# A change to a kernel

A Trainium2 kernel in raw Bass. Each change is traced through the code before it is run; then its result is given, and at the end why.

## The inputs

From the reference program:

~~~python
D_MODEL = 2048
BATCH = 1
SEQ = 512
DEPTH = 1
DEC_BATCH = 8
DEC_SEQ = 1
PAST_LEN = 4096
PAGE_SIZE = 128
D_MIX = D_MODEL
LRU_WIDTH = D_MIX // 2
LRU_HEADS = 8
LRU_BLOCK = LRU_WIDTH // LRU_HEADS
LRU_C = 8.0
CONV_W = 4
GDN_HEADS = 8
GDN_DK = 128
GDN_DV = (D_MIX - LRU_WIDTH) // GDN_HEADS
GDN_QK_WIDTH = GDN_HEADS * GDN_DK
GDN_V_WIDTH = GDN_HEADS * GDN_DV
GDN_CONV_DIM = 2 * GDN_QK_WIDTH + GDN_V_WIDTH
GDN_CHUNK = 64
IN_COLS = 2 * LRU_WIDTH + GDN_CONV_DIM + GDN_V_WIDTH + 2 * GDN_HEADS
N_MEM = 256
XA_HEADS = 4
XA_HEAD_DIM = D_MODEL // XA_HEADS
XA_WIDTH = XA_HEADS * XA_HEAD_DIM
D_FF = -(-8 * D_MODEL // (3 * 256)) * 256
EPS = 1e-6
kernel_name = 'hymba_rglru_gdn_memxattn_decoder_step'
F32 = jnp.float32
~~~

The reference program's inputs, by name, type and shape:

~~~text
x_prompt: float32 [1, 512, 2048]
x_sample: float32 [8, 1, 2048]
mem_prompt: float32 [1, 256, 2048]
state_lru_conv: float32 [1, 8, 3, 1024]
state_lru_h: float32 [1, 8, 1024]
state_gdn_conv: float32 [1, 8, 3, 3072]
state_gdn_S: float32 [1, 8, 8, 128, 128]
cache_mem_k: float32 [1, 8, 256, 4, 512]
cache_mem_v: float32 [1, 8, 256, 4, 512]
norm_mix_pre: float32 [1, 2048]
norm_mix_post: float32 [1, 2048]
w_in: float32 [1, 2048, 6160]
lru_conv_w: float32 [1, 4, 1024]
lru_conv_b: float32 [1, 1024]
lru_gate_x_w: float32 [1, 8, 128, 128]
lru_gate_x_b: float32 [1, 1024]
lru_gate_a_w: float32 [1, 8, 128, 128]
lru_gate_a_b: float32 [1, 1024]
lru_lambda: float32 [1, 1024]
gdn_conv_w: float32 [1, 4, 3072]
gdn_A_log: float32 [1, 8]
gdn_dt_bias: float32 [1, 8]
gdn_norm_w: float32 [1, 128]
w_out: float32 [1, 2048, 2048]
norm_xa_pre: float32 [1, 2048]
norm_xa_post: float32 [1, 2048]
norm_mem: float32 [1, 2048]
xa_wq: float32 [1, 2048, 2048]
xa_wk: float32 [1, 2048, 2048]
xa_wv: float32 [1, 2048, 2048]
xa_wo: float32 [1, 2048, 2048]
norm_ffn_pre: float32 [1, 2048]
norm_ffn_post: float32 [1, 2048]
ffn_w_gate: float32 [1, 2048, 5632]
ffn_w_up: float32 [1, 2048, 5632]
ffn_w_down: float32 [1, 5632, 2048]
~~~

## The kernel

This version passes the check below. Parts that the changes do not touch are left out, as marked.

~~~python
from contextlib import ExitStack
import itertools
import concourse.bass as bass
from concourse import mybir
from concourse.alu_op_type import AluOpType as ALU
ACT = mybir.ActivationFunctionType
AX_X = mybir.AxisListType.X
F32 = mybir.dt.float32
F32R = mybir.dt.float32r
P = 128
EPS = 1e-6
KS = 4
COLS = 256
RAW = 4
SPLIT = 2
class Gemm:
    def __init__(self, name, sources, iters, blocks, slabs, chunks, high, low, memory=False):
        self.name, self.sources, self.iters, self.blocks, self.slabs = name, sources, iters, blocks, slabs
# ... lines 19 to 24 left out
    def slab(self, it, jj):
        return it * (self.blocks * self.slabs) + (self.slab0 + jj)
    def block(self, it, j):
        return it * self.blocks + (self.block0 + j)
    def loads(self, it, jj):
        return it * (self.blocks * self.slabs // RAW) + ((self.slab0 + jj) // RAW + 1)
    def acc(self, j):
        return (self.block0 + j) % 2
def loop(engine, first, end, body):
    if end - first == 1:
        body(first)
    elif end > first:
        with engine.Fori(first, end) as i:
            body(i)
def build(nc, i, o):
    D = i["w_out"].shape[2]
    SEQ = i["x_prompt"].shape[1]
    B = i["x_sample"].shape[0]
    T = SEQ + B
    HALF = T // 2
    NC = D // P
# ... lines 46 to 52 left out
    MT = M // P
# ... lines 54 to 60 left out
    assert D % 1024 == 0 and T % 4 == 0 and HALF <= 512 and M == COLS and H == LC == TT * 2
# ... lines 62 to 69 left out
    with ExitStack() as ctx:
# ... lines 71 to 75 left out
        SEQUENCES = {
            "scalar": [("sp_exp", 2), ("beta", 1), ("gates", LC),
                       ("l2_squares", 2 * H), ("l2_root", 1), ("lru_tanh", 1), ("lru_sqrt", 1), ("s_bg_wide", 1), ("s_root", 1), ("gc_exps", 3), ("o_root", 1), ("mixed_high", 4), ("x_turns_taken", XT),
                       ("qs_rows", 4), ("k_t", NC // 2), ("s_exp", 1), ("os_rows", 1), ("s_o_high", 1), ("y_copied", XT + 3)],
# ... lines 80 to 84 left out
            "tensor": [("small_turned", 4), ("edge_turned", CC // 4), ("bg_turned", 1), ("gates_ready", LC), ("l2_summed", 2 * H),
                       ("l2_wide", 2 * H), ("s_wide_ready", 1), ("s_qk_ready", 1), ("s_wS", 1), ("s_rows_ready", 1),
                       ("s_o_summed", 1), ("s_outer", NB), ("gc_summed", 1), ("h_turned", 2), ("o_turned", H), ("x_turned", XT), ("qs_turned", 4), ("k_t_turned", NC // 2),
                       ("s_turned", 1), ("s_probs_turned", 1), ("s_valued", B * MT), ("os_turned", 1),
                       ("y_turned", XT + 3)],
            "pool": [("gated_x", 1), ("lru_out", 1), ("eye_b", 2)],
# ... lines 91 to 93 left out
        def after(name, count):
            return sem(name), IN_SEQUENCE[name][1] + count
        def sem(name):
            name = IN_SEQUENCE.get(name, (name, 0))[0]
            if name not in sems:
                sems[name] = ctx.enter_context(nc.semaphore(name))
            return sems[name]
# ... lines 101 to 108 left out
        CONV = (nc.sbuf_base + 31) // 32 * 32
# ... lines 110 to 123 left out
        w_raw = at("w_raw", [P, RAW, KS, COLS], F32, W0)
        w_high = at("w_high", [P, SPLIT, KS, COLS], F32R, W0 + RAW * SLAB)
        w_low = at("w_low", [P, SPLIT, KS, COLS], F32R, W0 + (RAW + SPLIT) * SLAB)
# ... lines 127 to 130 left out
        x_rows = at("x_rows", [P, TT, D], F32, H1)
        mem_rows = at("mem_rows", [P, MT, D], F32, M0)
        xs_rows = at("xs_rows", [P, D], F32, M0)
        kv_out = at("kv_out", [P, 2, MT, 2 * COLS], F32, M0 + D * 4)
        assert 2 * MT * 2 * COLS <= D
        norm_mem_row = at("norm_mem_row", [P, D], F32, M0 + 2 * D * 4)
        norm_x_row = at("norm_x_row", [P, D], F32, M0 + 3 * D * 4)
        squares_out = at("squares_out", [P, D], F32, XH)
# ... lines 139 to 172 left out
        S = [more(f"S{g}", [P, HG, P]) for g in range(2)]
# ... lines 174 to 190 left out
        SPW = LC + (TT + 1) * H
        sp = [more(f"softplus{k}", [P, SPW]) for k in range(6)]
# ... lines 193 to 206 left out
        assert BH * P * 4 <= (RAW + 2 * SPLIT) * SLAB
# ... lines 208 to 254 left out
        X_IN = W0 + (RAW + 2 * SPLIT) * SLAB
# ... lines 256 to 262 left out
        y_rows = at("y_rows", [P, TT, D], F32, SET)
        ys_rows = at("ys_rows", [P, D], F32, SET + KP * SLOT)
# ... lines 265 to 268 left out
        x_rows2 = at("x_rows2", [P, TT, D], F32, H1)
        xs_rows2 = at("xs_rows2", [P, D], F32, XL)
        XH_ = i["cache_mem_k"].shape[3]
        DC = D // XH_ // P
        SCALE = float(D // XH_) ** -0.5
        q_t = at("q_t", [P, NC, T], F32, M0)
        k_t = at("k_t", [P, NC, M], F32, H1)
        kv_rows = at("kv_rows", [P, MT, D], F32, H1 + NC * M * 4)
        top[0] = H0
        cache = more("cache", [P, 3, D])
        probs_t = more("probs_t", [P, MT, SEQ])
        probs = more("probs", [P, TT, M])
        s_scores = more("s_scores", [P, MT, B * XH_])
        eye_b = more("eye_b", [P, B, B])
        assert top[0] <= H1
        top[0] = CONV
        q_wide0 = more("q_wide0", [P, D])
        spread = more("spread", [P, MT, B, XH_, B])
        stats = more("stats", [P, 3, TT * XH_])
        s_stats = more("s_stats", [P, 4])
        assert top[0] <= arena0
        q_wide = [q_wide0[:], cache[:, 2, :]]
        s_probs = at("s_probs", [P, M], F32, CONV)
        qs_rows = at("qs_rows", [P, D], F32, CONV)
        os_rows = at("os_rows", [P, D], F32, H0)
        x_mid = nc.dram_tensor("x_mid", (P, NC * T), F32, kind="Internal").ap()
        q_mid = nc.dram_tensor("q_mid", (B, D), F32, kind="Internal").ap()
        ps = ctx.enter_context(nc.psum_tensor("ps", [P, 8, 512], F32))
        def cols(w, it, j, blocks, col0, k0, kn, width=COLS):
            rows = w[0].rearrange("(k p) n -> p k n", p=P)
            return rows[:, k0:k0 + kn, bass.ds(it * (blocks * width) + (col0 + j * width), width)]
        def plain(w, blocks, col0):
            def sources(it, j, s):
                return [(slice(0, COLS), cols(w, it, j, blocks, col0, s * KS, KS))]
# ... lines 303 to 312 left out
        SL = NC // KS
        g_wk = Gemm("wk", wide(i["xa_wk"]), D // COLS // 4, 2, 2 * SL, NC, mem_high, mem_low, memory=True)
        g_wv = Gemm("wv", wide(i["xa_wv"]), D // COLS // 4, 2, 2 * SL, NC, mem_high, mem_low, memory=True)
# ... lines 316 to 320 left out
        DB = D // COLS
        g_out = Gemm("out", plain(i["w_out"], 2, 0), DB // 2, 2, SL, NC, x_high, x_low)
        g_q = Gemm("q", plain(i["xa_wq"], 2, 0), DB // 2, 2, SL, NC, x_high, x_low)
        g_o = Gemm("o", plain(i["xa_wo"], 2, 0), DB // 2, 2, SL, NC, x_high, x_low)
        gemms = [g_wk, g_wv, g_lx, g_ly, g_qkv, g_z, g_bg, g_out, g_q, g_o]
        slab = block = 0
        for g in gemms:
            g.slab0, g.block0 = slab, block
            slab += g.iters * g.blocks * g.slabs
            block += g.iters * g.blocks
            assert g.slab0 % RAW == 0 and (g.blocks * g.slabs % RAW == 0) and (g.iters == 1 or g.blocks % 2 == 0)
        first_gemm, last_gemm = gemms[0], gemms[-1]
# ... lines 333 to 398 left out
        assert max(SCALE_AT) < g_wk.iters * g_wk.blocks * g_wk.slabs
        x_order = [*range(TT // 2, TT), *range(TT // 2), TT]
        assert NC * M * 4 == TT // 2 * D * 4
# ... lines 402 to 421 left out
        def gemm_convolved(engine, split, g, after_block, first, second):
            def body(it, start=False, end=False):
                for j in range(g.blocks):
                    for s in range(SPLIT + (not (start and j == 0)), g.slabs + SPLIT):
                        if s == g.slabs + SPLIT - 1:
                            after_block(it, j)
                        split(g, it, j * g.slabs + s)
                    first(it, j)
                    if not (end and j == g.blocks - 1):
                        split(g, it, (j + 1) * g.slabs + SPLIT)
                    second(it, j)
            body(0, start=True)
            loop(engine, 1, g.iters - 1, body)
            body(g.iters - 1, end=True)
        block_ = ctx.enter_context(nc.Block())
        @block_.gpsimd
        def _(pool):
# ... lines 439 to 446 left out
            for g, name in ((g_wk, "p_mem_k"), (g_wv, "p_mem_v")):
                out = o[name][0, 0].rearrange("(t p) h d -> p t (h d)", p=P)
                def store(it):
                    for j in range(g.blocks):
                        pool.wait_ge(sem("acc_taken"), g.block(it, j) + 1)
                        pool.dma_start(out[:, :, bass.ds((it * g.blocks + j) * g.width, g.width)],
                                       kv_out[:, g.acc(j)]).then_inc(sem(f"kv_stored{g.acc(j)}"), 16)
                loop(pool, 0, g.iters, store)
            pool.wait_ge(sem("conv_taken"), CC)
            for k, n in enumerate(("gdn_A_log", "gdn_dt_bias")):
                pool.dma_start(row_par[:, k, :], i[n].to_broadcast([P, H])).then_inc(sem("row_par_loaded"), 16)
# ... lines 458 to 492 left out
            pool.wait_ge(*after("lru_scanned", 1))
            pool.wait_ge(*after("normed", 2 * H))
            def chunk(n):
                later = type(n) is not int
                for g in range(2):
                    for dst, c0, name, used in ((keys, H, "keys", "qk_ready"), (values, 2 * H, "values", "v_turned")):
                        if later:
                            pool.wait_ge(*step(used, g, n - 1))
                        src = qkv[:].rearrange("p (c t) -> p c t", t=T)[:, c0 + g * HG:c0 + (g + 1) * HG, bass.ds(n * P, P)]
                        pool.tensor_copy(dst[g][:], src).then_inc(chunk_sem(name, g), 1)
                for g in range(2):
                    heads = bass.ds(n * H + g * HG, HG)
                    gw = gate[:, heads].rearrange("p (h a) -> p h a", a=1).to_broadcast([P, HG, P])
                    up = upper[:].rearrange("p (a j) -> p a j", a=1).to_broadcast([P, HG, P])
                    if later:
                        pool.wait_ge(*step(f"inv_t_ready{LEVELS - 1}", g, n - 1))
                    pool.tensor_tensor(inv[g][:], gw, up, ALU.mult).then_inc(chunk_sem("gate_wide", g), 1)
                for g in range(2):
                    heads = bass.ds(n * H + g * HG, HG)
                    low = lower[:].rearrange("p (a j) -> p a j", a=1).to_broadcast([P, HG, P])
                    up = upper[:].rearrange("p (a j) -> p a j", a=1).to_broadcast([P, HG, P])
                    bw = beta[:, heads].rearrange("p (h a) -> p h a", a=1).to_broadcast([P, HG, P])
                    pool.wait_ge(*step("decays", g, n))
                    pool.tensor_tensor(inner[g][:], inner[g][:], low, ALU.mult).then_inc(chunk_sem("inner_low", g), 1)
                    pool.wait_ge(*step("inner_low", g, n))
                    pool.tensor_tensor(inner[g][:], inner[g][:], bw, ALU.mult).then_inc(chunk_sem("inner_beta", g), 1)
                    pool.tensor_tensor(qk[g][:], qk[g][:], up, ALU.mult).then_inc(chunk_sem("qk_mask", g), 1)
                    q = qkv[:].rearrange("p (c t) -> p c t", t=T)[:, g * HG:(g + 1) * HG, bass.ds(n * P, P)]
                    pool.tensor_tensor(grow[g][:], grow[g][:], q, ALU.mult).then_inc(chunk_sem("q_scaled", g), 1)
            chunk(0)
            loop(pool, 1, TT, chunk)
            for g in range(2):
                pool.wait_ge(*step("S_done", g, TT - 1))
                pool.dma_start(o["p_gdn_S"][0, 0, g * HG:(g + 1) * HG].rearrange("h k v -> k h v"), S[g][:]).then_inc(sem("stored"), 16)
            pool.wait_ge(*after("h_rows", 2))
            pool.dma_start(o["p_lru_h"][0], h_rows[0:1, :]).then_inc(sem("stored"), 16)
            pool.dma_start(o["s_lru_h"][0], h_rows[1:1 + B, :]).then_inc(sem("stored"), 16)
            pool.wait_ge(sem("mixed_low"), 4)
            pool.dma_start(x_rows2[:], i["x_prompt"][0].rearrange("(t p) d -> p t d", p=P)).then_inc(sem("x_rows"), 16)
            def sum_squares(g, c0, tile):
                def block(it, first=False, end=False):
                    for j in range(g.blocks - end):
                        b = g.block(it, j)
                        v = tile[:].rearrange("p c t -> p (c t)")[:, bass.ds((it * g.blocks + j) * 2 * T, 2 * T)]
                        n = b - c0
                        pool.wait_ge(sem("acc_taken"), b + 1)
                        pool.tensor_tensor(sq[:].rearrange("p a t -> p (a t)"), v, v, ALU.mult).then_inc(sem("sq"), 1)
                        pool.wait_ge(sem("sq"), n * 3 + 1)
                        if first and j == 0:
                            pool.tensor_copy(ssum[:], sq[:, 0]).then_inc(sem("sq"), 1)
                        else:
                            pool.tensor_tensor(ssum[:], ssum[:], sq[:, 0], ALU.add).then_inc(sem("sq"), 1)
                        pool.wait_ge(sem("sq"), n * 3 + 2)
                        pool.tensor_tensor(ssum[:], ssum[:], sq[:, 1], ALU.add).then_inc(sem("sq"), 1)
                        pool.wait_ge(sem("sq"), n * 3 + 3)
                end = g.name == last_gemm.name
                block(0, True)
                loop(pool, 1, g.iters - end, block)
                if end:
                    block(g.iters - 1, end=True)
            sum_squares(g_out, g_out.block0, branch)
            pool.wait_ge(sem("slab_used"), g_q.slab0)
            pool.dma_start(xs_rows2[0:B, :], i["x_sample"][:, 0, :]).then_inc(sem("xs_rows"), 16)
            pool.wait_ge(*after("x_turned", TT // 2 * 4))
            pool.dma_start(kv_rows[:], o["p_mem_k"][0, 0].rearrange("(t p) h d -> p t (h d)", p=P)).then_inc(sem("k_rows"), 16)
            def sum_new_squares(r):
                for c in range(NC):
                    pool.wait_ge(sem("x_squares"), r * NC + c + 1)
                    if c == 0:
                        pool.tensor_copy(xsum[:], sq[:, 0]).then_inc(sem("x_added"), 1)
                    else:
                        pool.wait_ge(sem("x_added"), r * NC + c)
                        pool.tensor_tensor(xsum[:], xsum[:], sq[:, c % 2], ALU.add).then_inc(sem("x_added"), 1)
            sum_new_squares(0)
            pool.wait_ge(sem("x_new"), NC)
            pool.dma_start(x_mid, xt[:].rearrange("p c t -> p (c t)")).then_inc(sem("x_mid"), 16)
            pool.wait_ge(sem("x_mid"), 16)
            pool.wait_ge(sem("norm_low"), NC)
            pool.memset(eye_b[:], 0.0).then_inc(sem("eye_b"), 1)
            pool.wait_ge(*after("eye_b", 1))
# ... lines 573 to 598 stand in the diff
                pool.wait_ge(sem(f"h_stored{c % 2}"), 16 * (c // 2 + 1))
                if c >= 2:
                    pool.wait_ge(sem("h_split"), c - 1)
                pool.dma_start(h_in[c % 2][:], h_mid[:, c * T:(c + 1) * T]).then_inc(sem(f"h_loaded{c % 2}"), 16)
            for c in range(NC):
                pool.wait_ge(sem("out_squared"), c + 1)
                if c == 0:
                    pool.tensor_copy(ssum[:], sq[:, 0]).then_inc(sem("out_added"), 1)
                else:
                    pool.wait_ge(sem("out_added"), c)
                    pool.tensor_tensor(ssum[:], ssum[:], sq[:, c % 2], ALU.add).then_inc(sem("out_added"), 1)
            pool.wait_ge(sem("x_last"), 16 * 2)
            for c in range(1, NC, 2):
                pool.wait_ge(sem("post_last"), c + 1)
                pool.tensor_tensor(last(c), last(c), ffn_out[:, c], ALU.add).then_inc(sem("x_new_odd"), 1)
            pool.wait_ge(sem("stored"), 16 * (6 + 2 + 2))
        @block_.sync
        def _(sp):
            def load(g, it, jj):
                if g.name != first_gemm.name or type(it) is not int or it * g.blocks * g.slabs + jj >= RAW:
                    sp.wait_ge(sem("w_low_ready"), g.slab(it, jj) - (RAW - 1))
                parts = g.sources(it, jj // g.slabs, jj % g.slabs)
                kn = min(g.per_slab, g.chunks - jj % g.slabs * g.per_slab)
                for where, source in parts:
                    sp.dma_start(g.slab_of(w_raw, (g.slab0 + jj) % RAW)[:, 0:kn, where],
                                 source).then_inc(sem(f"w_loaded{(g.slab0 + jj) % RAW}"), 32 // len(parts))
            for t in range(MT):
                sp.dma_start(mem_rows[:, t, :], i["mem_prompt"][0, t * P:(t + 1) * P, :]).then_inc(sem(f"rows{t}"), 16)
            sp.dma_start(norm_mem_row[:], i["norm_mem"].to_broadcast([P, D])).then_inc(sem("norm_rows0"), 16)
            for jj in range(RAW):
                load(first_gemm, 0, jj)
            for tile, r, n, v in params:
                v = v.rearrange("(r p) -> r p", p=P) if len(v.shape) == 1 else v.rearrange("j (c p) -> j c p", p=P)
                if len(v.shape) == 3:
                    for j in range(TAPS):
                        m = n // TAPS
                        sp.dma_start(par_rows[r + j * m:r + (j + 1) * m, tile, :], v[j]).then_inc(sem("par_loaded"), 16)
                else:
                    sp.dma_start(par_rows[r:r + n, tile, :], v).then_inc(sem("par_loaded"), 16)
            for c0, cn, src in ((0, W, "state_lru_conv"), (W, QKV, "state_gdn_conv")):
                sp.dma_start(state_rows[0:B * (TAPS - 1), c0:c0 + cn],
                             i[src][0].rearrange("b j n -> (b j) n")).then_inc(sem("par_loaded"), 16)
            sp.dma_start(h0_rows[0:B, :], i["state_lru_h"][0]).then_inc(sem("par_loaded"), 16)
            sp.dma_start(norm_x_row[:], i["norm_mix_pre"].to_broadcast([P, D])).then_inc(sem("norm_rows1"), 16)
            for t in range(TT):
                sp.dma_start(x_rows[:, t, :], i["x_prompt"][0, t * P:(t + 1) * P, :]).then_inc(sem(f"rows{MT + t}"), 16)
            sp.wait_ge(sem("turned"), NC // 4)
            sp.dma_start(xs_rows[0:B, :], i["x_sample"][:, 0, :]).then_inc(sem(f"rows{MT + TT}"), 16)
            for g in gemms:
                if g.name == g_out.name:
                    sp.wait_ge(sem("slab_used"), g_out.slab0)
                    for k, n in enumerate(("lru_gate_a_w", "lru_gate_x_w")):
                        sp.dma_start(lru_w[:, k], i[n][0].rearrange("h i j -> i h j")).then_inc(sem("lru_w_loaded"), 16)
                    for b in range(B):
                        sp.dma_start(s_S[:, b * H:(b + 1) * H, :], i["state_gdn_S"][0, b].rearrange("h k v -> k h v")).then_inc(sem("s_S_loaded"), 16)
                    for b in range(B):
# ... lines 655 to 667 stand in the diff
                if type(n) is not int or n >= 4:
                    sp.wait_ge(sem("w_low"), n - 3)
                for half, rows in enumerate((up_rows, gate_rows)):
                    sp.dma_start(raw[k][:].rearrange("p a (b m) c -> p (a b) m c", m=2)[:, :, half],
                                 rows[:, KS * k:KS * (k + 1), bass.ds(u * P, P)]).then_inc(sem(f"raw_loaded{k}"), 16)
            def load_down(n):
                p, v, n0, _ = [u for u in UNITS if u[2] <= n][-1]
                sp.wait_ge(sem("w_low"), n - 3)
                c = PARTS[p][0] + KS * (n - n0)
                for a in range(2):
                    sp.dma_start(raw[n % 4][:, a].rearrange("p (b m) c -> p b (m c)", b=2),
                                 down_rows[:, c + 2 * a:c + 2 * a + 2, v * COLS:(v + 1) * COLS]).then_inc(sem(f"raw_loaded{n % 4}"), 16)
            def store_h(u, k):
                sp.wait_ge(sem("h_made"), u + 1)
                sp.dma_start(h_mid[:, bass.ds(u * T, T)], h_out[k][:]).then_inc(sem(f"h_stored{k}"), 16)
            sp.wait_ge(sem("slab_used"), g_o.slab0 + 1)
            load_up(0, 0)
            load_up(0, 1)
            sp.wait_ge(sem("w_low_ready"), CLASSIC)
            for k in (2, 3):
                load_up(0, k)
            for k in range(4):
                load_up(1, k)
            def up_loads(u, parity):
                for k in range(4):
                    load_up(u + 1, k)
                store_h(u - 1, parity)
            with sp.Fori(0, (FF - 2) // 2) as it:
                for k in range(2):
                    up_loads(it * 2 + (1 + k), k)
            for n in range(UP, UP + 4):
                load_down(n)
            store_h(FF - 2, 0)
            for n in range(UP + 4, UP + 6):
                load_down(n)
            store_h(FF - 1, 1)
            for n in range(UP + 6, END):
                load_down(n)
            sp.wait_ge(sem("w_used"), PART_SLAB[2])
            for kp in range(KP):
                sp.wait_ge(sem(f"x_kept{kp}"), 16)
            for k, c in enumerate((0, 12)):
                m = min(12, NC - c)
                sp.dma_start(x_last[k][:].rearrange("p c t -> p (c t)"), x_mid[:, c * T:(c + m) * T]).then_inc(sem("x_last"), 16)
            for q in range(4):
                sp.wait_ge(*after("y_copied", (q + 1) * (TT + 1)))
                d = slice(q * 512, (q + 1) * 512)
                sp.dma_start(o["y_prompt"][0, :, d].rearrange("(t p) d -> p t d", p=P), y_rows[:, :, d]).then_inc(sem("y_stored"), 16)
                sp.dma_start(o["y_sample"][:, 0, d], ys_rows[0:B, d]).then_inc(sem("y_stored"), 16)
            sp.wait_ge(sem("y_stored"), 16 * 8)
        @block_.scalar
        def _(act):
            def row_squares(tiles):
                for t in tiles:
                    rows, n, _ = row_tiles[t]
                    act.wait_ge(sem(f"rows{t}"), 16)
                    if t:
                        act.wait_ge(sem("row_squares"), t)
                    act.activation(squares_out[0:n], rows[0:n], ACT.Square, accum_out=ssq[0:n, t:t + 1]).then_inc(sem("row_squares"), 1)
            def row_root(k):
                act.wait_ge(sem("row_means"), k + 1)
                a, b = row_groups[k]
                act.activation(root[:, a:b], ms[:, a:b], ACT.Sqrt).then_inc(sem("row_roots"), 1)
            act.wait_ge(sem("ssq_clear"), 1)
            row_squares(range(0, MT))
            row_root(0)
            def split_high(g, it, jj):
                slot = (g.slab0 + jj) % SPLIT
                act.wait_ge(sem(f"w_loaded{(g.slab0 + jj) % RAW}"), g.loads(it, jj) * 32)
                if not (g.name == first_gemm.name and type(it) is int and it * g.blocks * g.slabs + jj < SPLIT):
                    act.wait_ge(sem("slab_used"), g.slab(it, jj) - (SPLIT - 1))
                act.activation(w_high[:, slot], w_raw[:, (g.slab0 + jj) % RAW], ACT.Copy).then_inc(sem("w_high_ready"), 1)
            def turn_high(n):
                for k in n:
                    t, c, per, rows, to = turns[k]
                    act.wait_ge(sem("turned"), k + 1)
                    act.activation(to[0], ps[:, turn_bank(k), 0:per * rows].rearrange("p (c t) -> p c t", c=per),
                                   ACT.Copy).then_inc(sem("turn_high"), 1)
            turn_high(range(0, mem_turns))
            split_high(first_gemm, 0, 0)
            split_high(first_gemm, 0, 1)
            def gemm(g, evacuate, peel=0, final=None):
                last = g.name in (last_gemm.name, g_bg.name)
                taken, rest = evacuate if type(evacuate) is tuple else (None, evacuate)
                def body(it, end=False):
                    for j in range(g.blocks):
                        for s in range(g.slabs if peel and type(it) is int and j == 0 else SPLIT, g.slabs + SPLIT):
                            if s == g.slabs and end and j == g.blocks - 1:
                                break
                            if taken and s == g.slabs + SPLIT - 1:
                                taken(it, j)
                            split_high(g, it, j * g.slabs + s)
                        (final if final and end and j == g.blocks - 1 else rest)(it, j)
                if peel:
                    body(0)
                loop(act, peel, g.iters - last, body)
                if last:
                    body(g.iters - 1, True)
            def acc_ready(g, it, j):
                act.wait_ge(sem("slab_used"), g.slab(it, (j + 1) * g.slabs - 1) + 1)
                return g.acc(j) * 4
            def take_kv(g):
                def evacuate(it, j):
                    b = acc_ready(g, it, j)
                    if not (g.name == first_gemm.name and type(it) is int and it == 0):
# ... lines 773 to 777 left out
            def gemm_kv(g):
                def body(it):
                    for j in range(g.blocks):
                        for s in range(SPLIT, g.slabs + SPLIT):
                            split_high(g, it, j * g.slabs + s)
                            if g.name == first_gemm.name:
                                n = (it * g.blocks + j) * g.slabs + s - SPLIT
# ... lines 785 to 789 left out
                if g.name == first_gemm.name:
                    for it in range(g.iters):
                        body(it)
                else:
                    loop(act, 0, g.iters, body)
# ... lines 795 to 798 left out
            for p in range(2):
                act.wait_ge(sem(f"kv_stored{p}"), 16 * (g_wk.iters + g_wv.iters))
            def take_convolved(g, func, out, c0):
                def pad(m):
                    def evacuate(it, j):
                        b = acc_ready(g, it, j)
                        chunk = it * (2 * g.blocks) + (2 * j + m)
# ... lines 806 to 821 left out
                def activate(m):
                    def evacuate(it, j):
                        chunk = it * (2 * g.blocks) + (2 * j + m)
# ... lines 825 to 834 left out
            def take(g, func, out):
                def evacuate(it, j):
                    b = acc_ready(g, it, j)
                    for m in range(2):
                        chunk = it * (2 * g.blocks) + (2 * j + m)
# ... lines 840 to 851 left out
            act.activation(sp[1][:], sp[1][:], ACT.Exp, scale=-1.0).then_inc(sem("sp_exp"), 1)
# ... lines 853 to 914 left out
            loop(act, 1, TT, chunk)
# ... lines 916 to 963 left out
            for k in range(XH_):
                act.wait_ge(*after("qs_turned", k + 1))
                act.activation(qs_rows[0:B, k * 512:(k + 1) * 512], ps[0:B, 4 + k, :], ACT.Copy).then_inc(sem("qs_rows"), 1)
# ... lines 967 to 980 left out
            for h in range(XH_):
# ... lines 982 to 988 left out
                for t in range(TT):
                    if h + 1 < XH_:
# ... lines 991 to 995 left out
            act.activation(s_probs[0:B * XH_], ps[0:B * XH_, 0, 0:M], ACT.Exp, bias=s_stats[0:B * XH_, 1:2], scale=SCALE,
                           accum_out=s_stats[0:B * XH_, 2:3]).then_inc(sem("s_exp"), 1)
            act.wait_ge(*after("s_valued", B * MT))
            act.activation(os_rows[0:B, :].rearrange("p (h d) -> p h d", h=XH_), ps[0:B, 4:4 + XH_, :], ACT.Copy).then_inc(sem("os_rows"), 1)
# ... lines 1000 to 1005 left out
            act.wait_ge(sem("slab_used"), g_o.slab0 + 1)
# ... lines 1007 to 1019 left out
            def last_taken(it, j):
                first_high(0)
                first_high(1)
                b = acc_ready(g_o, it, j)
# ... lines 1024 to 1027 left out
                take(g_o, ACT.Copy, flat(xa_out))(it, j)
            gemm(g_o, take(g_o, ACT.Copy, flat(xa_out)), final=last_taken)
# ... lines 1030 to 1137 left out
        def _(dve):
# ... lines 1139 to 1154 left out
            def row_rstd(k):
                a, b = row_groups[k]
                dve.wait_ge(sem("row_squares"), b)
                dve.tensor_scalar(ms[:, a:b], ssq[:, a:b], 1.0 / D, EPS, ALU.mult, ALU.add).then_inc(sem("row_means"), 1)
# ... lines 1159 to 1170 left out
                    dve.wait_ge(sem("turn_high"), k + 1)
                    dve.tensor_tensor(to[1], ps[:, turn_bank(k), 0:per * rows].rearrange("p (c t) -> p c t", c=per),
                                      to[0].bitcast(F32), ALU.subtract).then_inc(sem("turn_low"), 1)
# ... lines 1174 to 1176 left out
            def split_low(g, it, jj):
                slot = (g.slab0 + jj) % SPLIT
                dve.wait_ge(sem("w_high_ready"), g.slab(it, jj) + 1)
                dve.tensor_tensor(w_low[:, slot], w_raw[:, (g.slab0 + jj) % RAW], w_high[:, slot].bitcast(F32),
                                  ALU.subtract).then_inc(sem("w_low_ready"), 1)
            def gemm(g, evacuate, peel=0):
                last = g.name in (last_gemm.name, g_bg.name)
                taken, rest = evacuate if type(evacuate) is tuple else (None, evacuate)
                def body(it, end=False):
                    for j in range(g.blocks):
                        for s in range(g.slabs if peel and type(it) is int and j == 0 else SPLIT, g.slabs + SPLIT):
                            if s == g.slabs and end and j == g.blocks - 1:
                                break
                            if taken and s == g.slabs + SPLIT - 1:
                                taken(it, j)
                            split_low(g, it, j * g.slabs + s)
# ... lines 1193 to 1195 left out
                loop(dve, peel, g.iters - last, body)
                if last:
                    body(g.iters - 1, True)
            def nothing(it, j):
                pass
            def convolve(g, c0, w0, wn, bias):
                def half(m):
                    def evacuate(it, j):
                        chunk = it * (2 * g.blocks) + (2 * j + m)
# ... lines 1205 to 1207 left out
                        else:
                            dve.wait_ge(sem("padded"), it * g.blocks + (c0 // 2 + j + 1))
# ... lines 1210 to 1226 left out
            split_low(first_gemm, 0, 0)
            split_low(first_gemm, 0, 1)
            for n in range(g_wk.iters * g_wk.blocks):
                for s in range(SPLIT, g_wk.slabs + SPLIT):
                    split_low(g_wk, 0, n * g_wk.slabs + s)
                    k = n * g_wk.slabs + s - SPLIT
# ... lines 1233 to 1249 left out
            dve.wait_ge(sem("slab_used"), g_bg.slab0 + g_bg.slabs)
# ... lines 1251 to 1254 left out
            x, y, d, q, q2, pl = (t[:] for t in sp)
# ... lines 1256 to 1264 left out
            link(dve.tensor_tensor(heads, bg[:, :, 32:32 + H],
                                   row_par[:, 1].rearrange("p (a h) -> p a h", a=1).to_broadcast([P, TT + 1, H]), ALU.add))
# ... lines 1267 to 1281 left out
            dve.scalar_tensor_tensor(gate[:].rearrange("p (n h) -> p n h", h=H), heads, -1.0,
                                     row_par[:, 0].rearrange("p (a h) -> p a h", a=1).to_broadcast([P, TT + 1, H]),
# ... lines 1284 to 1304 left out
            def samples_start():
# ... lines 1306 to 1309 left out
                for k, t in enumerate((beta, gate)):
                    v = t[0:B, TT * H:(TT + 1) * H].rearrange("p (a h) -> p a h", a=1).to_broadcast([B, B, H])
                    e = ident[0:B, 0:B].rearrange("p (b a) -> p b a", a=1).to_broadcast([B, B, H])
# ... lines 1313 to 1321 left out
            def samples_step():
# ... lines 1323 to 1340 left out
                def diagonal(k):
                    if k >= 2:
                        dve.wait_ge(*after("s_outer", (k - 1) * SD // 4))
                    dve.tensor_tensor(s_diag[k % 2][:], s_rows[:, 0:1].to_broadcast([P, SD, P]),
                                      ident[:, k * SD:(k + 1) * SD].rearrange("p (m a) -> p m a", a=1).to_broadcast([P, SD, P]),
# ... lines 1346 to 1356 left out
            dve.tensor_copy(head_row[:], ident[:, 0:2 * H].rearrange("p (c a) -> p c a", a=1).to_broadcast([P, 2 * H, P])).then_inc(sem("head_row"), 1)
# ... lines 1358 to 1386 left out
            def wide(t, n, g):
                return t[:, bass.ds(n * H + g * HG, HG)].rearrange("p (h a) -> p h a", a=1).to_broadcast([P, HG, P])
            def bank(k):
                return ps[:, k, :].rearrange("p (h j) -> p h j", h=HG)
            def chunk(n):
# ... lines 1392 to 1410 left out
                eye = ident[:].rearrange("p (a j) -> p a j", a=1).to_broadcast([P, HG, P])
                for l in range(LEVELS):
                    mask = blocks_mask[:, l].rearrange("p (a j) -> p a j", a=1).to_broadcast([P, HG, P])
# ... lines 1414 to 1416 left out
                    for g in range(2):
                        if l == 0:
                            dve.wait_ge(*step("half0", g, n))
                            dve.tensor_tensor(inv_t[g][:], half_t[g][:], eye, ALU.add).then_inc(chunk_sem("inv_t0", g), 1)
                            pairs = pair_mask[:].rearrange("p (a j) -> p a j", a=1).to_broadcast([P, HG, P])
# ... lines 1422 to 1436 left out
            loop(dve, 0, TT, chunk)
# ... lines 1438 to 1453 left out
            for h in range(H):
                ins = dve.tensor_tensor(o4[:, 2 * H + h, 0:SEQ].rearrange("p (n v) -> p n v", v=P),
                                        o4[:, 2 * H + h, 0:SEQ].rearrange("p (n v) -> p n v", v=P),
                                        o_root[:, h * TT:(h + 1) * TT].rearrange("p (n a) -> p n a", a=1).to_broadcast([P, TT, P]), ALU.mult)
# ... lines 1458 to 1468 left out
            def rstd(r, bank):
                s = xsum if r % 2 else ssum
                dve.wait_ge(sem("summed"), r + 1)
                dve.tensor_scalar(two(s[:]), ps[:, bank:bank + 2, 0:HALF], 1.0 / D, EPS, ALU.mult, ALU.add).then_inc(sem("mean"), 1)
# ... lines 1473 to 1505 left out
            def scale_q(it, j):
# ... lines 1507 to 1509 left out
                dve.wait_ge(sem("slab_used"), g_q.slab(it, (j + 1) * g_q.slabs - 1) + 1)
                f = q_t[:].rearrange("p c t -> p (c t)")
                for m in range(2):
                    out = f[:, bass.ds((it * g_q.blocks + j) * (2 * T) + m * T, T)]
# ... lines 1514 to 1528 left out
            def sample_scores(k):
                b, c = k // MT, k % MT
                dve.wait_ge(sem(f"cache{c}"), 16 * (b + 1))
                dve.wait_ge(sem(f"q_wide{b % 2}"), 16 * (b // 2 + 1))
                hd = D // XH_
                for h in range(XH_):
                    tile = cache[:, c, h * hd:(h + 1) * hd]
                    ins = dve.tensor_tensor_reduce(tile, tile, q_wide[b % 2][:, h * hd:(h + 1) * hd], 1.0, 0.0, ALU.mult, ALU.add,
                                                   s_scores[:, c, b * XH_ + h:b * XH_ + h + 1])
                ins.then_inc(sem("s_scored"), 1)
# ... lines 1539 to 1547 left out
            for h in range(XH_):
                for t in range(TT):
                    if h + 1 < XH_:
# ... lines 1551 to 1556 left out
                    if h + 1 < XH_:
                        normalize(h + 1, t)
            R = B * XH_
# ... lines 1560 to 1566 left out
            dve.wait_ge(*after("eye_b", 2))
            for c in range(MT):
                for b in range(B):
                    p = ps[:, 1, c * R + b * XH_:c * R + (b + 1) * XH_].rearrange("p (h a) -> p h a", a=1).to_broadcast([P, XH_, B])
                    e = eye_b[:, b:b + 1, :].to_broadcast([P, XH_, B])
# ... lines 1572 to 1576 left out
            gemm(g_o, nothing)
            def slab_step(n, k, low=True, ahead=True, tile=None, loaded=None):
# ... lines 1579 to 1583 left out
                if ahead:
# ... lines 1585 to 1590 left out
                    dve.tensor_tensor(t[:, 0:2].rearrange("p s a c -> p a s c"), a[:, :, 0:1].to_broadcast([P, 2, 2, P]), a[:, :, 1:3],
# ... lines 1592 to 1642 left out
            rstd(2, g_o.acc(DB - 2) * 4)
# ... lines 1644 to 1655 left out
            def combine(n):
                dve.wait_ge(sem("done"), 6 * n + 3)
                dve.wait_ge(sem("first_copied"), n + 1)
                dve.tensor_tensor(prods[:, 0:7:6], ps[:, 1:3, 0:HALF], prods[:, 4:5].to_broadcast([P, 2, HALF]), ALU.add).then_inc(sem("combined"), 1)
# ... lines 1660 to 1664 left out
                dve.tensor_tensor(prods[:, 3:5], ps[:, 4:5, 0:HALF].to_broadcast([P, 2, HALF]), prods[:, 5:7], ALU.add).then_inc(sem("combined"), 1)
                dve.wait_ge(sem("w_used"), 4 * n + 4)
                if type(n) is int and n == 0:
                    dve.wait_ge(sem("xa_summed"), NC + 1)
                    dve.tensor_scalar(xsum[:, 0:SEQ], ps[:, 7, 0:SEQ], 1.0 / D, EPS, ALU.mult, ALU.add)
                    dve.tensor_scalar(xsum[:, SEQ:T], ps[:, 6, 512 - B:512], 1.0 / D, EPS, ALU.mult, ALU.add).then_inc(sem("xa_mean"), 1)
                dve.wait_ge(sem("combined"), 4 * n + 3)
                dve.tensor_tensor(prods[:, 1:3], ps[:, 5:7, 0:HALF], prods[:, 4:6], ALU.add).then_inc(sem("combined"), 1)
            def scale(u):
                dve.wait_ge(sem("combined"), 4 * u + 4)
                v = prods[:, 0:4].rearrange("p (c h) t -> p c (h t)", c=2)
                dve.tensor_tensor(v, v, xsum[:].rearrange("p (a t) -> p a t", a=1).to_broadcast([P, 2, T]), ALU.mult).then_inc(sem("scaled"), 1)
# ... lines 1677 to 1733 left out
            dve.tensor_scalar(two(ssum[:]), ps[:, 0:2, 0:HALF], 1.0 / D, EPS, ALU.mult, ALU.add).then_inc(sem("out_mean"), 1)
# ... lines 1735 to 1748 left out
        def _(pe):
# ... lines 1750 to 1755 left out
                        pe.wait_ge(sem("turn_low"), k - TURN_BANKS + 1)
# ... lines 1757 to 1777 left out
            pe.wait_ge(sem("turn_low"), mem_turns)
            def gemm(g, m_chunks=2, ready=None, after_first=None):
                def body(it):
                    for j in range(g.blocks):
# ... lines 1782 to 1787 left out
                        for s in range(g.slabs):
                            jj = j * g.slabs + s
                            slot = (g.slab0 + jj) % SPLIT
                            pe.wait_ge(sem("w_low_ready"), g.slab(it, jj) + 1)
# ... lines 1792 to 1810 left out
                peel = g.name == first_gemm.name or after_first is not None
                if peel:
                    body(0)
                loop(pe, int(peel), g.iters, body)
# ... lines 1815 to 1981 left out
            loop(pe, 1, TT, chunk)
# ... lines 1983 to 2003 left out
            def last_summed():
                bank = g_o.acc(DB - 2) * 4
# ... lines 2006 to 2011 left out
            def residual_sums(r):
                pe.wait_ge(sem("acc_taken"), g_o.block0 + DB - 1)
# ... lines 2014 to 2034 left out
            for k in range(XH_):
# ... lines 2036 to 2038 left out
            pe.wait_ge(*after("qs_rows", XH_))
# ... lines 2040 to 2060 left out
            pe.wait_ge(*after("qs_rows", XH_))
            pe.wait_ge(sem("v_rows"), 16)
            for h in range(XH_):
# ... lines 2064 to 2078 left out
                if h + 2 < XH_:
                    scores(h + 2)
            R = B * XH_
            pe.wait_ge(sem("s_scored"), B * MT)
            pe.wait_ge(sem("exponentials"), XH_ * TT)
# ... lines 2084 to 2091 left out
            pe.wait_ge(sem("probs_t"), XH_)
            pe.wait_ge(sem("pv_low"), NC)
            for k in range(B * MT):
                b, m = k // MT, k % MT
                pe.wait_ge(sem(f"values_in{k % 3}"), 16 * (k // 3 + 1))
                for h in range(XH_):
                    ins = pe.matmul(ps[0:B, 4 + h, :], spread[:, m, b, h, :], cache[:, k % 3, h * DC * P:(h + 1) * DC * P],
                                    start=k == 0, stop=k == B * MT - 1)
                ins.then_inc(sem("s_valued"), 1)
# ... lines 2101 to 2105 left out
            gemm(g_o)
            residual_sums(1)
            pe.wait_ge(sem("mean"), 3)
            pe.wait_ge(sem("acc_taken"), g_o.block0 + DB)
# ... lines 2110 to 2185 left out
def kernel(**inputs):
# ... lines 2187 to 2191 left out
    k, s = inputs["cache_mem_k"].shape, inputs["state_gdn_S"].shape
# ... lines 2193 to 2208 left out
~~~

## The check

Each version is built for the chip and then run in the instruction-level simulator with its race detector on. The run must end, and the outputs must be finite and agree with the reference within bounds. A version can fail by a data race, a semaphore race, a deadlock, NaN or inf, wrong values, a read of memory that it has not written, or a refusal by the build. The simulator fills memory that was never written with NaN and refuses most reads of bytes that still belong to an earlier tile.

## Change 1, to the kernel above

~~~diff
--- before.py
+++ after.py
@@ -573,26 +573,6 @@
             pool.affine_select(out=eye_b[:], in_=eye_b[:], compare_op=ALU.not_equal, fill=1.0, base=0,
                                pattern=[[1, B], [-1, B]], channel_multiplier=0).then_inc(sem("eye_b"), 1)
             pool.wait_ge(*after("eye_b", 2))
-            for c in range(2):
-                pool.dma_start(cache[:, c, :], i["cache_mem_k"][0, 0, c * P:(c + 1) * P].rearrange("m h d -> m (h d)")).then_inc(sem(f"cache{c}"), 16)
-            pool.wait_ge(*after("qs_rows", XH_))
-            pool.dma_start(q_mid, qs_rows[0:B, :]).then_inc(sem("q_mid"), 16)
-            pool.wait_ge(sem("q_mid"), 16)
-            for b in range(B):
-                if b >= 2:
-                    pool.wait_ge(sem("s_scored"), (b - 1) * MT)
-                pool.dma_start(q_wide[b % 2], q_mid[b:b + 1, :].to_broadcast([P, D])).then_inc(sem(f"q_wide{b % 2}"), 16)
-                for c in range(MT):
-                    if b:
-                        pool.wait_ge(sem("s_scored"), (b - 1) * MT + c + 1)
-                        pool.dma_start(cache[:, c, :], i["cache_mem_k"][0, b, c * P:(c + 1) * P].rearrange("m h d -> m (h d)")).then_inc(sem(f"cache{c}"), 16)
-            for k in range(B * MT):
-                if k < 3:
-                    pool.wait_ge(sem("s_scored"), B * MT)
-                else:
-                    pool.wait_ge(*after("s_valued", k - 2))
-                pool.dma_start(cache[:, k % 3, :],
-                               i["cache_mem_v"][0, k // MT, k % MT * P:(k % MT + 1) * P].rearrange("m h d -> m (h d)")).then_inc(sem(f"values_in{k % 3}"), 16)
             pool.wait_ge(*after("s_o_low", 1))
             sum_squares(g_o, g_o.block0 - DB, xa_out)
             for c in range(FF):
@@ -655,13 +635,39 @@
                         sp.wait_ge(sem("s_S_new"), (b + 1) * H // 4)
                         sp.dma_start(o["s_gdn_S"][0, b].rearrange("h k v -> k h v"), s_S[:, b * H:(b + 1) * H, :]).then_inc(sem("s_S_stored"), 16)
                     sp.wait_ge(sem("s_S_stored"), 16 * B)
+                if g.name == g_o.name:
+                    for jj in range(RAW):
+                        load(g, 0, jj)
+                    sp.wait_ge(*after("eye_b", 2))
+                for c in range(2):
+                    sp.dma_start(cache[:, c, :], i["cache_mem_k"][0, 0, c * P:(c + 1) * P].rearrange("m h d -> m (h d)")).then_inc(sem(f"cache{c}"), 16)
+                sp.wait_ge(*after("qs_rows", XH_))
+                sp.dma_start(q_mid, qs_rows[0:B, :]).then_inc(sem("q_mid"), 16)
+                sp.wait_ge(sem("q_mid"), 16)
+                for b in range(B):
+                    if b >= 2:
+                        sp.wait_ge(sem("s_scored"), (b - 1) * MT)
+                    sp.dma_start(q_wide[b % 2], q_mid[b:b + 1, :].to_broadcast([P, D])).then_inc(sem(f"q_wide{b % 2}"), 16)
+                    for c in range(MT):
+                        if b:
+                            sp.wait_ge(sem("s_scored"), (b - 1) * MT + c + 1)
+                            sp.dma_start(cache[:, c, :], i["cache_mem_k"][0, b, c * P:(c + 1) * P].rearrange("m h d -> m (h d)")).then_inc(sem(f"cache{c}"), 16)
+                for k in range(B * MT):
+                    if k < 3:
+                        sp.wait_ge(sem("s_scored"), B * MT)
+                    else:
+                        sp.wait_ge(*after("s_valued", k - 2))
+                    sp.dma_start(cache[:, k % 3, :],
+                                   i["cache_mem_v"][0, k // MT, k % MT * P:(k % MT + 1) * P].rearrange("m h d -> m (h d)")).then_inc(sem(f"values_in{k % 3}"), 16)
+                    for jj in range(RAW, g.blocks * g.slabs):
+                        load(g, 0, jj)
                 def loads(it, g=g):
                     for jj in range(g.blocks * g.slabs):
                         load(g, it, jj)
                 if g.name == first_gemm.name:
                     for jj in range(RAW, g.blocks * g.slabs):
                         load(g, 0, jj)
-                loop(sp, 1 if g.name == first_gemm.name else 0, g.iters, loads)
+                loop(sp, 1 if g.name in (first_gemm.name, g_o.name) else 0, g.iters, loads)
             gate_rows, up_rows, down_rows = (i[n][0].rearrange("(k p) n -> p k n", p=P) for n in ("ffn_w_gate", "ffn_w_up", "ffn_w_down"))
             def load_up(u, k):
                 n = 4 * u + k
~~~

### Trace

1. The diff, in order.
 - Hunk 1, pool queue: removes the `cache` key loads, the `q_mid` store, the `q_wide` broadcasts and the value loads. The waits that go with them are `qs_rows` XH_, `q_mid` 16, `s_scored` and `s_valued`. What stays is `pool.wait_ge(*after("eye_b", 2))`, then `pool.wait_ge(*after("s_o_low", 1))`.
 - Hunk 2a, sync queue, inside `for g in gemms:`: adds `if g.name == g_o.name:` with RAW early loads and a wait on `eye_b`.
 - Hunk 2b, sync queue: adds the moved loads into `cache`, `q_mid` and `q_wide`, using semaphores `cache0/1`, `q_mid`, `q_wide0/1` and `values_in0..2`.
 - Hunk 2c, sync queue: adds `for jj in range(RAW, g.blocks * g.slabs): load(g, 0, jj)` at the end of the value loop.
 - Hunk 2d: the final `loop(sp, ...)` now starts at 1 for `g_o` as well as for the first gemm.

2. Hunk 1 alone. Does pool lose an ordering it needs? After the removal pool runs from `eye_b` to `s_o_low`. By its name and its place in the scalar/vector tables, `s_o_low` is an event on the sample-output side, but the line that raises it is left out. `sum_squares(g_o, ...)` still waits `acc_taken` at `b + 1` for each block before reading `xa_out`. So the printed consumer keeps a data wait of its own. No fault is established here.

3. Operand legality of the moved transfers. Each is a DRAM-to-SBUF or SBUF-to-DRAM copy in F32 with no cast and no accumulate. The Trainium skill ties casts and accumulation to the GpSimd path, but not plain copies like these, so SP may issue these. The broadcast source `q_mid[b:b + 1, :].to_broadcast([P, D])` repeats a source, which is allowed. The increments stay 16. This closes.

4. Scope of hunk 2b. Which gemms does it run for? The line `if g.name == g_o.name:` stands at the indent of the loop body. Under it, one level deeper, are only `for jj in range(RAW): load(g, 0, jj)` and `sp.wait_ge(*after("eye_b", 2))`. The next line, `for c in range(2):`, is back at the indent of the `if`. So are `sp.wait_ge(*after("qs_rows", XH_))`, the `q_mid` store, `for b in range(B):` and `for k in range(B * MT):`. All of these therefore belong to `for g in gemms:` and not to the conditional. `gemms = [g_wk, g_wv, ..., g_o]`, so the first trip has `g = g_wk`.

5. First trip by hand, `g = g_wk`. `NC = 2048 / 128 = 16`, `SL = 16 / 4 = 4`. `g_wk` has `iters = 2048 // 256 // 4 = 2`, `blocks = 2`, `slabs = 2 * SL = 8`, so 2 * 2 * 8 = 32 slabs, with `slab0 = 0`. Before the loop SP has issued `for jj in range(RAW): load(first_gemm, 0, jj)`, which is slabs 0 to 3. Each of `w_loaded0..3` reaches 32.
 Inside the loop the `g_out` and `g_o` conditions are false. SP issues the two `cache` loads with no wait, then stops at `sp.wait_ge(*after("qs_rows", XH_))`, with `XH_ = 4`.
 The lines that would load slabs 4 onward, `for jj in range(RAW, g.blocks * g.slabs): load(g, 0, jj)` (under `first_gemm`, and again in the value loop), stand after that wait on the same queue.

6. Can `qs_rows` still be reached without slab 4? The increment is `act.activation(qs_rows[0:B, ...]).then_inc(sem("qs_rows"), 1)`, on the scalar queue, after the `loop(act, 1, TT, chunk)` of the GDN part. Scalar comes to it only after its splits for the earlier gemms.
 `split_high(g_wk, 0, 4)` waits `sem("w_loaded0")` at `g.loads(0, 4) * 32`. `loads(0, 4) = (0 + 4) // 4 + 1 = 2`, so the threshold is 64. `w_loaded0` holds 32, from slab 0 only. Slabs 0 to 3 pass with `loads = 1`, threshold 32.
 For the first gemm, `gemm_kv` calls `split_high` for `s` from SPLIT up to `g.slabs + SPLIT - 1`, that is slabs 2 to 9 for block 0. So slab 4 is met on the third trip of the first block.

7. Could another queue raise `w_loaded0`, or could the shared sequence semaphore meet the `qs_rows` threshold early? The increments of `w_loaded*` come from `load`, a function of the sync block, and `sp` is its only printed issuer.
 `after("qs_rows", 4)` resolves to the sequence's semaphore plus a base. In the printed "scalar" list the base adds `sp_exp`, `beta`, `gates` and the rest that precede `qs_rows`. All of those are raised by scalar after its gemm loops up to `g_bg`, the first of them being the `sp_exp` activation. None is raised while scalar stands at slab 4. The threshold is out of reach.

8. The cycle is then closed. SP waits for `qs_rows`, raised by scalar. Scalar waits for `w_loaded0 >= 64`, raised by SP behind its wait. The vector engine follows scalar through `w_high_ready`. PE follows the vector engine through `w_low_ready`. Pool's `store` waits `acc_taken`, which needs the first block's 8 slabs. No engine has a way out, on any schedule.

9. The early `cache` loads. `cache` is placed by `top[0] = H0` and `cache = more("cache", [P, 3, D])`. On the first trip these DMAs have no wait on whatever lives at H0 then. Does that collide with a live tile? The address lines that put tiles at H0 in the first phase are left out. A race is possible, but the printed lines do not show it.

10. Hunk 2c and the tail, had the run come that far. The `for jj in range(RAW, ...)` stands inside `for k in range(B * MT)`, so with B = 8 and MT = 2 slabs 4 onward would be issued 16 times per gemm. For `g_o`, `blocks * slabs = 2 * 4 = 8`, so 4 loads per trip where 4 in all are wanted. The `w_loaded` counts would overshoot `loads * 32`, and later slabs would land in ring slots out of step. The first gemm is already stopped, so this is met later.

11. Weighing. The certain fault, met first and independent of timing, is the SP wait on `qs_rows` in the very first trip over `gemms`, ahead of the loads that the same chain needs. The possible race at H0 rests on unseen lines, and the repeated loads lie behind the stop. The forecast is that the engines wait on each other for ever in the `g_wk` gemm.

Verdict before the run: it deadlocks (chance of passing: 2 in 100).

### Result

The version failed with a data race.

~~~text
RaceCondition: Single-core race (core 0)
WRITE(cache_194) without proper synchronization with prior op READ(mem_high_59) which is DVE instruction #7, but this WRITE is only synchronized with DVE instructions through #5. The current op is SDMA packets on HWDGE queue of SP (qSPDynamicHW) engines 0,1,2,3,4,5,6,7,8,9,10,11,12,13,14,15 (#36 on engine 0).
Prior Instruction I-7140 : DVE TensorTensor wait:S[turn_high]>=1 out=[dt.float32r@mem_low_60_set:[[4096, 128], [256, 4], [1, 128]]] in=[dt.float32@ps_set+512:[[4096, 128], [1, 512]], dt.float32@mem_high_59_set:[[4096, 128], [256, 4], [1, 128]]] op=AluOpType.subtract  update:S[turn_low]++1
Current Instruction I-918 :  SP DMACopy out=[dt.float32@cache_194_set:[[6144, 128], [1, 2048]]] in=[dt.float32@in_cache_mem_k_set:[[2048, 128], [1, 2048]]] queue=qSPDynamicHW mode=Copy oob_is_err=True cce_op=AluOpType.bypass single_packet=False ant_dge_precooked=True  update:S[cache0]+=16
~~~

## Trying a fix

Steps 4 and 9 found it: I-918, SP's `cache0` load on the `g_wk` trip, overwrites `mem_high_59`, which DVE #7 (I-7140) reads; SP is ordered only through #5. The moved block must sit under `if g.name == g_o.name:`, which also puts step 10's `for jj` after the `for k` loop.

~~~diff
--- before.py
+++ after.py
@@ -640,23 +640,23 @@
                         load(g, 0, jj)
                     sp.wait_ge(*after("eye_b", 2))
-                for c in range(2):
-                    sp.dma_start(cache[:, c, :], i["cache_mem_k"][0, 0, c * P:(c + 1) * P].rearrange("m h d -> m (h d)")).then_inc(sem(f"cache{c}"), 16)
-                sp.wait_ge(*after("qs_rows", XH_))
-                sp.dma_start(q_mid, qs_rows[0:B, :]).then_inc(sem("q_mid"), 16)
-                sp.wait_ge(sem("q_mid"), 16)
-                for b in range(B):
-                    if b >= 2:
-                        sp.wait_ge(sem("s_scored"), (b - 1) * MT)
-                    sp.dma_start(q_wide[b % 2], q_mid[b:b + 1, :].to_broadcast([P, D])).then_inc(sem(f"q_wide{b % 2}"), 16)
-                    for c in range(MT):
-                        if b:
-                            sp.wait_ge(sem("s_scored"), (b - 1) * MT + c + 1)
-                            sp.dma_start(cache[:, c, :], i["cache_mem_k"][0, b, c * P:(c + 1) * P].rearrange("m h d -> m (h d)")).then_inc(sem(f"cache{c}"), 16)
-                for k in range(B * MT):
-                    if k < 3:
-                        sp.wait_ge(sem("s_scored"), B * MT)
-                    else:
-                        sp.wait_ge(*after("s_valued", k - 2))
-                    sp.dma_start(cache[:, k % 3, :],
+                    for c in range(2):
+                        sp.dma_start(cache[:, c, :], i["cache_mem_k"][0, 0, c * P:(c + 1) * P].rearrange("m h d -> m (h d)")).then_inc(sem(f"cache{c}"), 16)
+                    sp.wait_ge(*after("qs_rows", XH_))
+                    sp.dma_start(q_mid, qs_rows[0:B, :]).then_inc(sem("q_mid"), 16)
+                    sp.wait_ge(sem("q_mid"), 16)
+                    for b in range(B):
+                        if b >= 2:
+                            sp.wait_ge(sem("s_scored"), (b - 1) * MT)
+                        sp.dma_start(q_wide[b % 2], q_mid[b:b + 1, :].to_broadcast([P, D])).then_inc(sem(f"q_wide{b % 2}"), 16)
+                        for c in range(MT):
+                            if b:
+                                sp.wait_ge(sem("s_scored"), (b - 1) * MT + c + 1)
+                                sp.dma_start(cache[:, c, :], i["cache_mem_k"][0, b, c * P:(c + 1) * P].rearrange("m h d -> m (h d)")).then_inc(sem(f"cache{c}"), 16)
+                    for k in range(B * MT):
+                        if k < 3:
+                            sp.wait_ge(sem("s_scored"), B * MT)
+                        else:
+                            sp.wait_ge(*after("s_valued", k - 2))
+                        sp.dma_start(cache[:, k % 3, :],
                                    i["cache_mem_v"][0, k // MT, k % MT * P:(k % MT + 1) * P].rearrange("m h d -> m (h d)")).then_inc(sem(f"values_in{k % 3}"), 16)
                     for jj in range(RAW, g.blocks * g.slabs):
~~~

The block now runs once, in the `g_o` trip, behind the wait on `eye_b`, the point from which pool issued these loads before. Slabs 4 to 7 of `g_o` load once, after the value loads. Slabs 0 and 1, split early, are loaded before the block, so no new cycle shows. The risk is an ordering that pool held through its own earlier queue or lost with its removed waits, in lines left out. Chance of passing: 82 in 100.

The patched version passed the check.

The run confirms that the block under the `g_o` condition, behind `eye_b`, is free of races and deadlocks in the simulator; the patched version was not run on a chip. The patch cures the fault, gives up no part of the move and adds no wait. The `for jj` placement was not tested alone.

## Why change 1 failed

The rule is that a write into reused memory must be ordered after the last use, read or write, of the tile that lay there. `cache` follows the reset `top[0] = H0`, so its bytes served other tiles earlier. Before the change these loads stood in the pool queue behind its waits on `x_mid`, `norm_low` and `eye_b`, in the late phase.

A chip could be harmed too: the Trainium skill says engines run in parallel and synchronize only through semaphores, so the load can overwrite `mem_high` while it is in use.

The trace in hindsight. Step 9 went wrong in weight. It saw the unguarded `cache` loads, and said of them "A race is possible, but the printed lines do not show it." Step 11 then ranked the hang as "met first". But step 5 had already put these two DMAs ahead of the `qs_rows` wait, at the start of the run, so an overlap with a tile that the engines use before they hang is met before the hang. Printed evidence pointed to overlap: `cache = more("cache", [P, 3, D])` follows the reset `top[0] = H0`, and the guards of the first `cache` writes lay in the order of the pool queue (`norm_low`, `eye_b`), which the first trip left behind. Which tile lies there is left out, so the exact pair could not be named.

Steps 4 to 8 find the right indentation fault, and the hang they trace is sound but unreached. Step 10 is right that the loads repeat, but its close is wrong: a slab's slot is `(g.slab0 + jj) % RAW` however often it is loaded, so the slots stay in step, and it is the `w_loaded` counts that go wrong. Step 2 cites the place of `s_o_low` in the scalar/vector tables, but no printed table lists it; nothing turns on that.

To carry over. When a block of DMAs moves to another queue's loop, check which `if` or `for` its indentation gives it, and check its first unguarded write into reused memory before any later wait that would hang.
